# A change to a kernel

A Trainium2 kernel in Tile for eight cores. Each change is traced through the code before it is run; then its result is given, and at the end why.

## The inputs

From the reference program:

~~~python
D_MODEL = 1024
BATCH = 1
SEQ = 2048
DEPTH = 1
N_META = 16
RWKV_WIDTH = D_MODEL // 2
HEAD_DIM = 64
RWKV_HEADS = RWKV_WIDTH // HEAD_DIM
W_LORA = 64
A_LORA = 64
G_LORA = 128
RWKV_PROJ = 3 * RWKV_WIDTH + W_LORA + A_LORA + G_LORA
RWKV_SPLITS = [RWKV_WIDTH, 2 * RWKV_WIDTH, 3 * RWKV_WIDTH, 3 * RWKV_WIDTH + W_LORA, 3 * RWKV_WIDTH + W_LORA + A_LORA]
GN_EPS = 64e-5
S5_WIDTH = D_MODEL // 2
S5_GROUP = 16
S5_GROUPS = S5_WIDTH // S5_GROUP
S5_STATE = 64
N_BRANCH = 2
PROJ_WIDTH = RWKV_PROJ + S5_WIDTH + N_BRANCH * D_MODEL
D_FF = 2816
CONV_W = 3
RMS_EPS = 1e-6
kernel_name = "rwkv7_s5_gated_hybrid_block"
~~~

The reference program's inputs, by name, type and shape, before any split over the cores:

~~~text
x: bfloat16 [1, 2048, 1024]
meta_tokens: bfloat16 [16, 1024]
norm_mix_pre: bfloat16 [1, 1024]
norm_mix_post: bfloat16 [1, 1024]
w_in: bfloat16 [1, 1024, 4352]
rwkv_shift_mu: bfloat16 [1, 1792]
rwkv_w0: bfloat16 [1, 512]
rwkv_w_up: bfloat16 [1, 64, 512]
rwkv_a0: bfloat16 [1, 512]
rwkv_a_up: bfloat16 [1, 64, 512]
rwkv_g_up: bfloat16 [1, 128, 512]
rwkv_k_k: bfloat16 [1, 512]
rwkv_k_a: bfloat16 [1, 512]
rwkv_r_k: bfloat16 [1, 8, 64]
rwkv_ln_gain: bfloat16 [1, 512]
rwkv_ln_bias: bfloat16 [1, 512]
rwkv_w_branch: bfloat16 [1, 512, 1024]
s5_lambda_re: bfloat16 [1, 32, 64]
s5_lambda_im: bfloat16 [1, 32, 64]
s5_log_dt: bfloat16 [1, 32]
s5_b_re: bfloat16 [1, 32, 64, 16]
s5_b_im: bfloat16 [1, 32, 64, 16]
s5_c_re: bfloat16 [1, 32, 16, 64]
s5_c_im: bfloat16 [1, 32, 16, 64]
s5_d: bfloat16 [1, 512]
s5_w_glu: bfloat16 [1, 512, 2048]
w_out: bfloat16 [1, 1024, 1024]
norm_ffn_pre: bfloat16 [1, 1024]
norm_ffn_post: bfloat16 [1, 1024]
ffn_w_up: bfloat16 [1, 1024, 5632]
ffn_conv_w: bfloat16 [1, 3, 2816]
ffn_conv_b: bfloat16 [1, 2816]
ffn_w_down: bfloat16 [1, 2816, 1024]
~~~

## The kernel

This version passes the check below. Parts that the changes do not touch are left out, as marked.

~~~python
import contextlib
import numpy as np
import ml_dtypes
from concourse import bass, mybir
from concourse.kernels.custom_comms.mesh import tile_mesh_allgather_device, tile_mesh_alltoall_device
F32 = mybir.dt.float32
BF = mybir.dt.bfloat16
ACT = mybir.ActivationFunctionType
OP = mybir.AluOpType
KAPPA = float(np.exp(-0.5) / 2)
NJ = 34
NC5 = 258
GROUPS = [list(range(8))]
DBG = None
def input_shard_spec():
    a = ("core_a", "core_b", "hbm")
    return {
        "s5_lambda_re": (None, a, None),
        "s5_lambda_im": (None, a, None),
        "s5_log_dt": (None, a),
        "s5_b_re": (None, a, None, None),
        "s5_b_im": (None, a, None, None),
        "s5_c_re": (None, a, None, None),
        "s5_c_im": (None, a, None, None),
        "s5_d": (None, a),
    }
def const_tables():
    p = np.arange(128)[:, None]
    f = np.arange(128)[None, :]
# ... lines 30 to 66 left out
def kernel(tc, ins, outs):
    nc = tc.nc
    V, S, G, T = nc.vector, nc.scalar, nc.gpsimd, nc.tensor
# ... lines 70 to 76 left out
    with es:
# ... lines 78 to 89 left out
        dp = es.enter_context(tc.tile_pool(name="dram", bufs=1, space=bass.MemoryType.DRAM))
        es.enter_context(nc.allow_low_precision(reason="bf16"))
        def ps(dt=F32, n=512):
            return pp.tile([128, n], dt, name="ps", tag="ps", bufs=5)
        def pf(dt=F32, n=512):
            return pp.tile([128, n], dt, name="pf", tag="pf", bufs=3)
        def dbg(name, ap):
            if DBG is not None:
                DBG(nc, name, ap)
        x = ins["x"][0]
        xm = [n1.tile([128, 1024], BF, name="xm%d" % i) for i in range(2)]
        xb = n1.tile([17, 2, 1024], BF, name="xb")
        xh = n1.tile([17, 1024], BF, name="xh")
        idb = cp.tile([128, 128], BF, name="idb")
        tb = cp.tile([128, tab_np.shape[1]], BF, name="tb")
        st = cp.tile([128, stab_np.shape[1]], F32, name="st")
# ... lines 106 to 111 left out
        C = {n: tb[:, 128 * i:128 * i + 128] for i, n in enumerate(names)}
        SC = {n: st[:, i:i + 1] for i, n in enumerate(sn)}
        o_ = len(sn)
        PW = st[:, o_:o_ + 36]
# ... lines 116 to 120 left out
        w8 = {}
        def wload(name, dram_ap, nk, cols, eng=None):
            t = wp.tile([128, 4096], BF, name="w8", tag="w8", bufs=4)
            v = t[:, 0:nk * cols].rearrange("p (k c) -> p k c", k=nk)
            (eng or nc.sync).dma_start(out=v, in_=dram_ap.rearrange("(k p) c -> p k c", p=128))
            w8[name] = v
            return v
        w_in = ins["w_in"][0]
        rows0 = cp.tile([128, 128], BF, name="rows0")
        rows1 = cp.tile([128, 128], BF, name="rows1")
# ... lines 131 to 146 left out
        ones = cp.tile([128, 128], BF, name="ones")
        V.memset(ones[:], 1.0)
        wup = cp.tile([128, 512], BF, name="wup")
        aup = cp.tile([128, 512], BF, name="aup")
        gup = cp.tile([128, 512], BF, name="gup")
# ... lines 152 to 163 left out
        PD = cp.tile([128, 40], F32, name="PD")
# ... lines 165 to 168 left out
        hnT = ap_.tile([128, 8, 273], BF, name="hnT")
        hT = ap_.tile([128, 8, 258], BF, name="hT")
        ss = n1.tile([128, 3], F32, name="ss")
        V.memset(ss[:], 1.0)
        wrm = n1.tile([128, 1], F32, name="wrm")
        S.activation(wrm[:], PD[:, 30:31], ACT.Sqrt)
        hns = [n1.tile([128, 1024], BF, name="hn%d" % i) for i in range(3)]
        slot = (pidv + 7) // 8
        V.tensor_copy(xh[:], xb[:, bass.ds(slot, 1), :].rearrange("p o f -> p (o f)"))
        tiles = [(xm[0], 128, 17), (xm[1], 128, 145), (xh, 17, 0)]
# ... lines 179 to 191 left out
        P0 = cp.tile([128, 128], F32, name="P0")
        pt = pf(BF, 1024)
        T.transpose(pt[:, 0:128], rows0[:], ident)
        V.tensor_copy(P0[:], pt[:, 0:128])
        def par(nm, i):
            return P0[:, off[nm] + i:off[nm] + i + 1]
        for i, k1 in ((0, 8), (2, 8), (1, 4)):
# ... lines 199 to 209 left out
        Cmat = cp.tile([128, 128], BF, name="Cmat")
        V.scalar_tensor_tensor(Cmat[:], C["blk"], -1.0 / 64, ident, OP.mult, OP.add)
        blk2 = cp.tile([128, 2], BF, name="blk2")
        V.tensor_copy(blk2[:], C["blk"].rearrange("p (h x) -> p h x", x=64)[:, :, 0])
        zer = cp.tile([128, 128], BF, name="zer")
        V.memset(zer[:], 0.0)
        def proj(w, m, c0=0, c1=273, ps=ps):
            pt = ps()
            for k in range(8):
                T.matmul(pt[:, 0:c1 - c0], w[:, k, 128 * m:128 * m + 128], hnT[:, k, c0:c1], start=k == 0, stop=k == 7)
            return pt
        def shift(pt, mi, out, n=272):
            q = tp.tile([128, 272], F32, name="q")
            S.activation(q[:, 0:n], pt[:, 1:1 + n], ACT.Copy, scale=PD[:, mi:mi + 1])
            V.scalar_tensor_tensor(out, pt[:, 0:n], par("mu", mi), q[:, 0:n], OP.mult, OP.add)
        zb1 = n1.tile([128, 2], F32, name="zb1")
# ... lines 226 to 228 left out
        wa = rp.tile([128, 272], BF, name="wa")
        gd = rp.tile([128, 272], BF, name="gd")
# ... lines 231 to 237 left out
        SEG = [(0, 128, 0), (128, 128, 129), (256, 16, 258)]
        thw = pr.tile([128, 4, 275], F32, name="thw", tag="fA")
        G.memset(thw[:], 0.0)
        rst = pr.tile([128, 4, 275], F32, name="rst", tag="fB")
# ... lines 242 to 244 left out
        tha = pr.tile([128, 4, 272], BF, name="tha")
# ... lines 246 to 254 left out
        cw = pr.tile([128, 4, 275], F32, name="cw")
        V.tensor_tensor_scan(cw.rearrange("p m t -> p (m t)"), rst.rearrange("p m t -> p (m t)"), thw.rearrange("p m t -> p (m t)"), 0.0, OP.mult, OP.add)
        Ew = pr.tile([128, 4, 275], F32, name="Ew", tag="fB")
        Ei = pr.tile([128, 4, 275], F32, name="Ei", tag="fA")
# ... lines 259 to 262 left out
        kr_ = pr.tile([128, 4, 272], BF, name="kr_")
        vv = rp.tile([128, 4, 272], BF, name="vv")
        rr = pr.tile([128, 4, 272], BF, name="rr")
        for m in range(4):
            shift(proj(w8["k"], m), 4 + m, kr_[:, m, :])
        kkn = pr.tile([128, 4, 272], BF, name="kkn")
        kst = ps()
        for m in range(4):
            sq = pr.tile([128, 272], BF, name="kksq", bufs=4)
# ... lines 272 to 274 left out
        nr = pr.tile([128, 24], F32, name="nr")
        S.activation(nr[:], kst[:, 0:24], ACT.Sqrt)
        V.tensor_scalar(nr[:], nr[:], 1e-12, None, OP.max)
        nrb = pr.tile([128, 24], BF, name="nrb")
# ... lines 279 to 288 left out
        kp = pr.tile([128, 4, 272], BF, name="kp")
        bb = pr.tile([128, 4, 272], BF, name="bb")
# ... lines 291 to 300 left out
        AR, BK, RT, BKH = [], [], [], []
        dec = rp.tile([128, 2, 4], F32, name="dec")
        for ci, (t0, L, q0) in enumerate(SEG):
            ar = rp.tile([128, 4, 2, L], BF, name="ar%d" % ci)
            bk = rp.tile([128, 4, 2, L], BF, name="bk%d" % ci)
# ... lines 306 to 311 left out
            rt = rp.tile([128, 4, L], BF, name="rt%d" % ci)
            G.tensor_tensor(rt[:], ar[:, :, 1, :], C["drow"][:, 0:L].unsqueeze(1).to_broadcast([128, 4, L]), OP.mult)
            RT.append(rt)
            if ci < 2:
                V.tensor_copy(dec[:, ci, :], Ew[:, :, q0 + 128])
                bh = rp.tile([128, 4, 2, 128], BF, name="bh%d" % ci)
# ... lines 318 to 334 left out
        P1 = cp.tile([128, 128], F32, name="P1")
# ... lines 336 to 338 left out
        us = s5p.tile([128, 4, 8, NJ], BF, name="us", tag="s1")
# ... lines 340 to 342 left out
        u_d = dp.tile([512, 272], BF, name="u_d")
        nc.sync.dma_start(out=u_d.rearrange("(m p) x -> p m x", p=128), in_=us.rearrange("p m s j -> p m (s j)"))
        U5 = s5p.tile([128, 32, NJ], BF, name="U5", tag="s2")
# ... lines 346 to 349 left out
        UA = s5p.tile([128, 8, 4, NJ], BF, name="UA", tag="s3")
        tile_mesh_alltoall_device(tc, UA.rearrange("p r g j -> p r (g j)"), U5.rearrange("p (r g) j -> p r (g j)", g=4), replica_groups=GROUPS)
        s5_params(nc, tc, sx, s5p, n1, pf, C, ident)
        bon = rp.tile([128, 4, 258], BF, name="bon")
        for m in range(4):
            rk = tp.tile([128, 258], BF, name="rkp", tag="b1", bufs=4)
# ... lines 356 to 364 left out
        ch = e_ch.enter_context(tc.sbuf_pool(name="chain", bufs=1, side="right", reuse_waits="tile"))
        RPT = rp.tile([128, 4, 272], BF, name="RPT")
        YL = rp.tile([128, 4, 272], F32, name="YL")
        EX = rp.tile([128, 4, 128], BF, name="EX")
        gg = rp.tile([128, 4, 258], BF, name="gg")
        PHI = [None, rp.tile([128, 4, 128], BF, name="phi1"), rp.tile([128, 4, 128], BF, name="phi2")]
        PSI = [None, rp.tile([128, 4, 128], BF, name="psi1"), rp.tile([128, 4, 128], BF, name="psi2")]
        def solve(ci, L, heads, tt, tn, res):
            H = len(heads)
            W = H * L
            Nb = ch.tile([128, H, L], BF, name="Nb" + tn)
            for e in sorted({e for e, _ in heads}):
                hs = [(i, p) for i, (ee, p) in enumerate(heads) if ee == e]
                sl = slice(64 * e, 64 * e + 64)
                if L == 128:
                    for i, p in hs:
                        pt = ps()
                        T.matmul(pt[:, 0:256], BK[ci][sl, p, 0, :], AR[ci][sl, p].rearrange("p a t -> p (a t)"), start=True, stop=True)
                        T.matmul(pt[:, 256:512], BK[ci][sl, p, 1, :], AR[ci][sl, p].rearrange("p a t -> p (a t)"), start=True, stop=True)
                        V.tensor_tensor(tt[:, i, :], pt[:, :], mask512, OP.mult)
                else:
                    pt = ps()
                    for i, p in hs:
                        o = 4 * L * p
                        T.matmul(pt[0:L, o:o + 2 * L], BK[ci][sl, p, 0, :], AR[ci][sl, p].rearrange("p a t -> p (a t)"), start=True, stop=True)
                        T.matmul(pt[0:L, o + 2 * L:o + 4 * L], BK[ci][sl, p, 1, :], AR[ci][sl, p].rearrange("p a t -> p (a t)"), start=True, stop=True)
                    for i, p in hs:
                        o = 4 * L * p
                        V.tensor_tensor(tt[0:L, i, :].rearrange("p (a t) -> p a t", a=4), pt[0:L, o:o + 4 * L].rearrange("p (a t) -> p a t", a=4),
                                        mask512[0:L].rearrange("p (a t) -> p a t", a=4)[:, :, 0:L], OP.mult)
                if L < 128:
                    pn = ps()
                    for i, p in hs:
                        T.matmul(pn[0:L, L * p:L * p + L], AR[ci][sl, p, 0, :], BK[ci][sl, p, 0, :], start=True, stop=True)
                    i0 = hs[0][0]
                    V.tensor_tensor(Nb[0:L, i0:i0 + 4, :], pn[0:L, 0:4 * L].rearrange("p (a t) -> p a t", a=4), C["mn"][0:L, 0:L].unsqueeze(1).to_broadcast([L, 4, L]), OP.mult)
            if L == 128:
                pn = ps(BF, 1024)
                for i in range(H):
                    T.transpose(pn[:, 128 * i:128 * i + 128], tt[:, i, 0:128], ident)
                S.copy(Nb[:], pn[:, 0:512].rearrange("p (a t) -> p a t", a=4))
            def mk(nm):
                return C[nm][0:L, 0:L].unsqueeze(1).to_broadcast([L, H, L])
            idm = mk("ident")
            Q = ch.tile([128, H, L], BF, name="Q" + tn, bufs=2)
            Tm = ch.tile([128, H, L], BF, name="T" + tn, bufs=2)
            V.tensor_tensor(Q[0:L], tt[0:L, :, 0:L], mk("l1u"), OP.mult)
            V.tensor_tensor(Q[0:L], Q[0:L], idm, OP.add)
            if L == 128:
                pn = ps(BF, 1024)
                for i in range(H):
                    T.transpose(pn[:, 128 * i:128 * i + 128], Q[:, i, :], ident)
                S.copy(Tm[:], pn[:, 0:512].rearrange("p (a t) -> p a t", a=4))
            else:
                G.tensor_tensor(Tm[0:L], Nb[0:L], mk("l1"), OP.mult)
                G.tensor_tensor(Tm[0:L], Tm[0:L], idm, OP.add)
            M = ch.tile([128, H, L], BF, name="M" + tn)
            V.tensor_tensor(M[0:L], Nb[0:L], mk("l2"), OP.mult)
            yield
            nlev = 6 if L == 128 else 4
            for l in range(2, nlev + 1):
                pw_ = ps()
                for i in range(H):
                    T.matmul(pw_[0:L, L * i:L * i + L], M[0:L, i, :], Q[0:L, i, :], start=True, stop=True)
                if l < nlev:
                    M = ch.tile([128, H, L], BF, name="M" + tn)
                    (V if l == 2 else G).tensor_tensor(M[0:L], Nb[0:L], mk("l%d" % (l + 1)), OP.mult)
                W1 = ch.tile([128, H, L], BF, name="W1" + tn)
                S.copy(W1[0:L], pw_[0:L, 0:W].rearrange("p (a t) -> p a t", a=H))
                pq = ps()
                for i in range(H):
                    T.matmul(pq[0:L, L * i:L * i + L], Tm[0:L, i, :], W1[0:L, i, :], start=True, stop=True)
                Qn = ch.tile([128, H, L], BF, name="Q" + tn, bufs=2)
                V.tensor_tensor(Qn[0:L], pq[0:L, 0:W].rearrange("p (a t) -> p a t", a=H), Q[0:L], OP.add)
                Q = Qn
                if l < nlev:
                    ptm = ps()
                    T.matmul(ptm[0:L, 0:W], ident[0:L, 0:L], Tm[0:L].rearrange("p a t -> p (a t)"), start=True, stop=False)
                    for i in range(H):
                        T.matmul(ptm[0:L, L * i:L * i + L], W1[0:L, i, :], Tm[0:L, i, :], start=False, stop=i == H - 1)
                    Tn = ch.tile([128, H, L], BF, name="T" + tn, bufs=2)
                    S.copy(Tn[0:L], ptm[0:L, 0:W].rearrange("p (a t) -> p a t", a=H))
                    Tm = Tn
                elif L == 128:
                    ptm = ps()
                    for i in range(H):
                        T.matmul(ptm[0:64, 64 * i:64 * i + 64], W1[:, i, 0:64], Tm[:, i, 0:64], start=True, stop=True)
                    Tn = ch.tile([128, H, L], BF, name="T" + tn, bufs=2)
                    V.tensor_tensor(Tn[0:64, :, 0:64], ptm[0:64, 0:256].rearrange("p (a t) -> p a t", a=H), Tm[0:64, :, 0:64], OP.add)
                    Tm = Tn
                yield
            if L == 128:
                pw_ = ps()
                for i in range(H):
                    T.matmul(pw_[0:64, 64 * i:64 * i + 64], Nb[64:128, i, 0:64], Q[64:128, i, 64:128], start=True, stop=True)
                W1 = ch.tile([128, H, L], BF, name="W1" + tn)
                S.copy(W1[0:64, :, 0:64], pw_[0:64, 0:256].rearrange("p (a t) -> p a t", a=H))
                pq = ps()
                for i in range(H):
                    T.matmul(pq[0:64, 64 * i:64 * i + 64], Tm[0:64, i, 0:64], W1[0:64, i, 0:64], start=True, stop=True)
                V.tensor_copy(Q[0:64, :, 64:128], pq[0:64, 0:256].rearrange("p (a t) -> p a t", a=H))
            res.append(Q)
        def pre(ci):
            t0, L, q0 = SEG[ci]
            pt = pf(BF, 1024)
            for p in range(4):
                T.transpose(pt[0:L, 128 * p:128 * p + 128], AR[ci][:, p, 0, :], ident)
                T.transpose(pt[0:L, 512 + 128 * p:640 + 128 * p], vv[:, p, t0:t0 + L], ident)
            A2 = ch.tile([128, 2, 4, 128], BF, name="A2", bufs=2)
            Vt = ch.tile([128, 4, 128], BF, name="Vt", bufs=2)
            S.activation(A2[0:L, 0].rearrange("p a t -> p (a t)"), pt[0:L, 0:512], ACT.Copy, scale=SC["akt"][0:L])
            S.copy(Vt[0:L], pt[0:L, 512:1024].rearrange("p (a t) -> p a t", a=4))
            BH = dW = None
            if ci < 2:
                pt = pf(BF, 1024)
                for p in range(4):
                    for a in range(2):
                        T.transpose(pt[:, 256 * p + 128 * a:256 * p + 128 * a + 128], BKH[ci][:, p, a, :], ident)
                BH = ch.tile([128, 4, 2, 128], BF, name="BH", bufs=2)
                S.activation(BH.rearrange("p a b t -> p (a b t)"), pt[:, :], ACT.Copy, scale=SC["bkl"])
                dW = ch.tile([128, 4, 128], BF, name="dW", bufs=1)
                for p in range(4):
                    G.tensor_scalar(dW[:, p, :], ident, dec[:, ci, p:p + 1], float(np.exp(-KAPPA * 128)), OP.mult, OP.mult)
            return A2, Vt, BH, dW
        def tail(ci, opnd, tts, qf):
            t0, L, q0 = SEG[ci]
            W = 4 * L
            A2, Vt, BH, dW = opnd
            pv = ps()
            for p in range(4):
                for e in range(2):
                    T.matmul(pv[0:L, 128 * p + 64 * e:128 * p + 64 * e + 64], tts(e, p, 2), Vt[0:L, p, 64 * e:64 * e + 64], start=True, stop=True)
            S.copy(A2[0:L, 1], pv[0:L, :].rearrange("p (a t) -> p a t", a=4))
            U = ch.tile([128, 2, 4, 128], BF, name="U", bufs=2)
            for b in range(2):
                pu = ps()
                for pe in range(4):
                    p, e = 2 * b + pe // 2, pe % 2
                    T.matmul(pu[0:L, 128 * pe:128 * pe + 128], qf(e, p), A2[0:L, :, p, 64 * e:64 * e + 64], start=True, stop=True)
                o = U[0:L, :, 2 * b:2 * b + 2, :].rearrange("t u p (e v) -> t (p e) u v", e=2)
                i_ = pu[0:L, :].rearrange("t (q u v) -> t q u v", u=2, v=64)
                if b == 0:
                    S.copy(o, i_)
                else:
                    V.tensor_copy(o, i_)
            yield
            if ci < 2:
                pg = ps()
                for p in range(4):
                    T.matmul(pg[:, 128 * p:128 * p + 128], U[:, 0, p, :], BH[:, p, 0, :], start=True, stop=False)
                    T.matmul(pg[:, 128 * p:128 * p + 128], ident, dW[:, p, :], start=False, stop=True)
                GT = ch.tile([128, 4, 128], BF, name="GT")
                blkb = C["blk"].unsqueeze(1).to_broadcast([128, 4, 128])
                V.tensor_tensor(GT[:], pg.rearrange("p (a t) -> p a t", a=4), blkb, OP.mult)
                ph = ps()
                for p in range(4):
                    o = ph[:, 128 * p:128 * p + 128]
                    T.matmul(o, BH[:, p, 0, :], U[:, 1, p, :], start=True, stop=False)
                    T.matmul(o, BH[:, p, 1, :], Vt[:, p, :], start=False, stop=ci == 0)
                    if ci == 1:
                        T.matmul(o, GT[:, p, :], PSI[1][:, p, :], start=False, stop=True)
                V.tensor_tensor(PSI[ci + 1][:], ph.rearrange("p (a t) -> p a t", a=4), blkb, OP.mult)
                if ci == 1:
                    for e in range(2):
                        sl = slice(64 * e, 64 * e + 64)
                        S.copy(EX[sl, :, 64:128], ph[sl].rearrange("p (a t) -> p a t", a=4)[:, :, 64 * e:64 * e + 64])
                    pf_ = ps()
                    for p in range(4):
                        T.matmul(pf_[:, 128 * p:128 * p + 128], PHI[1][:, p, :], GT[:, p, :], start=True, stop=True)
                    for e in range(2):
                        sl = slice(64 * e, 64 * e + 64)
                        (V.tensor_copy if e else S.copy)(EX[sl, :, 0:64], pf_[sl].rearrange("p (a t) -> p a t", a=4)[:, :, 64 * e:64 * e + 64])
                    tile_mesh_allgather_device(tc, EXA, EX.rearrange("p a b -> p (a b)"), "R p f -> S p R f", replica_groups=GROUPS, stream="rk")
                pf_ = ps()
                for p in range(4):
                    o = pf_[:, 128 * p:128 * p + 128]
                    if ci == 0:
                        T.matmul(o, BH[:, p, 0, :], U[:, 0, p, :], start=True, stop=False)
                        T.matmul(o, ident, dW[:, p, :], start=False, stop=True)
                    else:
                        T.matmul(o, GT[:, p, :], PHI[1][:, p, :], start=True, stop=True)
                if ci == 0:
                    V.tensor_tensor(PHI[1][:], pf_.rearrange("p (a t) -> p a t", a=4), blkb, OP.mult)
                else:
                    S.copy(PHI[2][:], pf_.rearrange("p (a t) -> p a t", a=4))
            yield
            pr_ = ps()
            for p in range(4):
                for e in range(2):
                    T.matmul(pr_[64 * e:64 * e + 64, L * p:L * p + L], U[0:L, 0, p, 64 * e:64 * e + 64], tts(e, p, 1), start=True, stop=True)
            if ci == 0:
                V.tensor_tensor(RPT[:, :, 0:L], pr_[:, 0:W].rearrange("p (a t) -> p a t", a=4), RT[ci][:], OP.add)
            else:
                RH = ch.tile([128, 4, L], BF, name="RH%d" % ci)
                V.tensor_tensor(RH[:], pr_[:, 0:W].rearrange("p (a t) -> p a t", a=4), RT[ci][:], OP.add)
            py = ps()
            for p in range(4):
                for e in range(2):
                    o = py[64 * e:64 * e + 64, L * p:L * p + L]
                    T.matmul(o, U[0:L, 1, p, 64 * e:64 * e + 64], tts(e, p, 1), start=True, stop=False)
                    T.matmul(o, Vt[0:L, p, 64 * e:64 * e + 64], tts(e, p, 3), start=False, stop=ci == 0)
                if ci > 0:
                    T.matmul(py[:, L * p:L * p + L], PSI[ci][:, p, :], RH[:, p, :], start=False, stop=True)
            if ci > 0:
                pz = ps()
                for p in range(4):
                    T.matmul(pz[:, L * p:L * p + L], PHI[ci][:, p, :], RH[:, p, :], start=True, stop=True)
                S.copy(RPT[:, :, t0:t0 + L], pz[:, 0:W].rearrange("p (a t) -> p a t", a=4))
            S.copy(YL[:, :, t0:t0 + L], py[:, 0:W].rearrange("p (a t) -> p a t", a=4))
        def weave(gens, stagger=1):
            live = list(gens)
            started = 1
            while live:
                for g in live[:started]:
                    if next(g, StopIteration) is StopIteration:
                        live.remove(g)
                        started -= 1
                started = min(len(live), max(started, 0) + stagger)
        EXt = wp.tile([128, 4096], BF, name="EXA", tag="w8", bufs=4)
        EXA = EXt.rearrange("p (r f) -> p r f", r=8)
        tt_, Q_ = {}, {}
        gens = []
        for ci in range(2):
            for e in range(2):
                tt_[ci, e] = ch.tile([128, 4, 512], BF, name="tt%d_%d" % (ci, e))
                Q_[ci, e] = []
                gens.append(solve(ci, 128, [(e, p) for p in range(4)], tt_[ci, e], "%d%d" % (ci, e), Q_[ci, e]))
        ttt = ch.tile([128, 8, 64], BF, name="ttt")
        Qt = []
        gens.append(solve(2, 16, [(e, p) for e in range(2) for p in range(4)], ttt, "t", Qt))
        weave(gens)
        def acc(ci):
            if ci < 2:
                return (lambda e, p, i: tt_[ci, e][:, p, 128 * i:128 * i + 128]), (lambda e, p: Q_[ci, e][0][:, p, :])
            return (lambda e, p, i: ttt[0:16, 4 * e + p, 16 * i:16 * i + 16]), (lambda e, p: Qt[0][0:16, 4 * e + p, :])
        weave([tail(ci, pre(ci), *acc(ci)) for ci in range(3)])
        dbg("EX", EX)
        dbg("YL", YL)
        wload("g3", w_in[:, 3840:4352], 8, 512)
        wload("glu1", ins["s5_w_glu"][0][:, 1024:2048], 4, 1024)
        wload("glu0", ins["s5_w_glu"][0][:, 0:1024], 4, 1024)
        y5 = s5_main(nc, tc, s5p, tp, pf, C, UA, sx, dbg)
        y_d = dp.tile([512, 272], BF, name="y_d")
        y5v = y5.rearrange("p r g j -> p (r g) j")
        for t_ in range(8):
            (nc.sync if t_ % 2 else nc.gpsimd).dma_start(out=y_d.rearrange("(g h) (t j) -> t h g j", h=16, t=8)[t_], in_=y5v[16 * t_:16 * t_ + 16])
        yT = ap_.tile([128, 4, 272], BF, name="yT")
        nc.sync.dma_start(out=yT[:], in_=y_d.rearrange("(m p) x -> p m x", p=128))
        dbg("yT", yT)
        for m in range(4):
            pt = pf()
            T.matmul(pt[:, 0:258], gup[:, 128 * m:128 * m + 128], gd[:, 14:272], start=True, stop=True)
            S.copy(gg[:, m, :], pt[:, 0:258])
        gates = ap_.tile([128, 16, 258], BF, name="gates")
        for b in range(4):
            for m in range(4):
                pt = proj(w8["g%d" % b], m, 15, 273, pf)
                S.activation(gates[:, 4 * b + m, :], pt[:, 0:258], ACT.Tanh, scale=0.5)
            gs = 0.5 if b < 2 else 0.25
            G.tensor_scalar(gates[:, 4 * b:4 * b + 4], gates[:, 4 * b:4 * b + 4], gs, gs, OP.mult, OP.add)
        def tokstat(pt, col, a, n, first, last):
            for i, c in enumerate(TOK3):
                T.matmul(pt[:, 3 * col + i:3 * col + i + 1], a[:, c:c + 128], ones[:, 0:1], start=False, stop=last and i == 2)
        TOK3 = (2, 130, 0)
        BACK3 = ((2, 0, 128), (130, 0, 128), (0, 0, 2))
        shh = cp.tile([128, 3], F32, name="shh")
        hst = pf()
        T.matmul(hst[:, 0:3], zer[:], zer[:, 0:3], start=True, stop=False)
        for m in range(8):
            sq = tp.tile([128, 258], BF, name="hsq", tag="b1", bufs=4)
            G.tensor_tensor(sq[:], hT[:, m, :], hT[:, m, :], OP.mult)
            tokstat(hst, 0, sq, 258, False, m == 7)
        V.tensor_copy(shh[:], hst[:, 0:3])
        SALL = po.tile([128, 8, 4, 64], BF, name="SALL")
        V.memset(SALL[:, 0], 0.0)
        SBD = po.tile([128, 4, 128], BF, name="SBD")
        V.memset(SBD[:], 0.0)
        EXv = EXA.rearrange("p r (a b) -> p r a b", a=4)
        V.tensor_copy(SALL[:, 1], EXv[:, 0, :, 64:128])
        for j in range(1, 7):
            pt = [ps(), ps()]
            T.matmul(pt[1][64:128, 0:256], ident[64:128, 64:128], EXv[64:128, j, :, 64:128], start=True, stop=False)
            for e in range(2):
                sl = slice(64 * e, 64 * e + 64)
                for p in range(4):
                    T.matmul(pt[e][sl, 64 * p:64 * p + 64], EXv[sl, j, p, 0:64], SALL[sl, j, p, :], start=e == 0, stop=e == 0 or p == 3)
            V.tensor_tensor(SALL[0:64, j + 1], pt[0][0:64, 0:256].rearrange("p (a b) -> p a b", a=4), EXv[0:64, j, :, 64:128], OP.add)
            S.copy(SALL[64:128, j + 1], pt[1][64:128, 0:256].rearrange("p (a b) -> p a b", a=4))
        for e in range(2):
            V.tensor_copy(SBD[64 * e:64 * e + 64, :, 64 * e:64 * e + 64], SALL[64 * e:64 * e + 64, bass.ds(pidv, 1), :, :].rearrange("p o a b -> p (o a) b"))
        dbg("SALL", SALL)
        for m in range(8):
            pa, pb = pf(), pf()
            for k in range(4):
                T.matmul(pb[:, 0:272], w8["glu1"][:, k, 128 * m:128 * m + 128], yT[:, k, :], start=k == 0, stop=k == 3)
            for k in range(4):
                T.matmul(pa[:, 0:272], w8["glu0"][:, k, 128 * m:128 * m + 128], yT[:, k, :], start=k == 0, stop=k == 3)
            th = tp.tile([128, 272], F32, name="thg")
            S.activation(th[:], pb[:, 0:272], ACT.Tanh, scale=0.5)
            zg = tp.tile([128, 272], BF, name="zg")
            V.scalar_tensor_tensor(zg.rearrange("p (j t) -> p t j", t=8), th.rearrange("p (t j) -> p t j", t=8), 1.0, pa[:, 0:272].rearrange("p (t j) -> p t j", t=8), OP.add, OP.mult)
            G.tensor_tensor(gates[:, 8 + m, :], zg[:, 14:272], gates[:, 8 + m, :], OP.mult)
        dbg("mixb", gates)
        yg = po.tile([128, 4, 258], BF, name="yg")
        gst = ps()
        for m in range(4):
            pt = ps()
            T.matmul(pt[:, 0:258], SBD[:, m, :], RPT[:, m, 14:272], start=True, stop=True)
            y_ = tp.tile([128, 258], BF, name="y_", tag="b1", bufs=4)
            V.tensor_tensor(y_[:], pt[:, 0:258], YL[:, m, 14:272], OP.add)
            if m == 0:
                dbg("y0", y_)
            pc_ = ps()
            T.matmul(pc_[:, 0:258], Cmat[:], y_[:], start=True, stop=True)
            sq = tp.tile([128, 258], BF, name="ysq", tag="b1", bufs=4)
            S.activation(sq[:], pc_[:, 0:258], ACT.Square)
            for i, c in enumerate(TOK3):
                T.matmul(gst[:, 8 * i + 2 * m:8 * i + 2 * m + 2], sq[:, c:c + 128], blk2[:], start=True, stop=True)
            V.tensor_copy(RPT[:, m, 14:272], pc_[:, 0:258])
        gr = po.tile([128, 24], F32, name="gr")
        grb = po.tile([128, 24], BF, name="grb")
        S.activation(gr[:], gst[:, 0:24], ACT.Sqrt, bias=epsg, scale=1.0 / 64)
        V.reciprocal(gr[:], gr[:])
        V.tensor_copy(grb[:], gr[:])
        for m in range(4):
            pt = ps()
            for i, (c, t0, n) in enumerate(BACK3):
                for e in range(2):
                    T.matmul(pt[64 * e:64 * e + 64, c:c + n], grb[:, 8 * i + 2 * m + e:8 * i + 2 * m + e + 1].to_broadcast([128, 64]), ident[:, t0:t0 + n], start=True, stop=True)
            yn = tp.tile([128, 258], BF, name="yn", tag="b1", bufs=4)
            V.scalar_tensor_tensor(yn[:], RPT[:, m, 14:272], par("lg", m), pt[:, 0:258], OP.mult, OP.mult)
            V.scalar_tensor_tensor(yn[:], yn[:], par("lb", m), bon[:, m, :], OP.add, OP.add)
            V.tensor_tensor(yg[:, m, :], yn[:], gg[:, m, :], OP.mult)
        dbg("yg", yg)
        wload("wbr", ins["rwkv_w_branch"][0], 4, 1024)
        for m in range(8):
            pt = ps()
            for k in range(4):
                T.matmul(pt[:, 0:258], w8["wbr"][:, k, 128 * m:128 * m + 128], yg[:, k, :], start=k == 0, stop=k == 3)
            V.tensor_tensor(gates[:, m, :], pt[:, 0:258], gates[:, m, :], OP.mult)
            V.tensor_tensor(gates[:, m, :], gates[:, m, :], gates[:, 8 + m, :], OP.add)
        mixi = gates
        e_ch.close()
        e_rp.close()
        e_s5.close()
        e_po.close()
        r2 = contextlib.ExitStack()
        lp = r2.enter_context(tc.sbuf_pool(name="late", bufs=1, side="right", reuse_waits="tile"))
        wload("wo0", ins["w_out"][0][:, 0:512], 8, 512)
        wload("wo1", ins["w_out"][0][:, 512:1024], 8, 512)
        mg = lp.tile([128, 8, 258], BF, name="mg")
        mf = lp.tile([128, 8, 258], BF, name="mf")
        hg = lp.tile([128, 8, 258], BF, name="hg")
        for m in range(8):
            G.tensor_scalar(hg[:, m, :], hT[:, m, :], par("gfp", m), None, OP.mult)
        pgf = cp.tile([128, 8], F32, name="pgf")
        V.tensor_tensor(pgf[:], P0[:, off["gmp"]:off["gmp"] + 8], P0[:, off["gfp"]:off["gfp"] + 8], OP.mult)
        pst = ps()
        T.matmul(pst[:, 0:9], zer[:], zer[:, 0:9], start=True, stop=False)
        for m in range(8):
            pt = pf()
            for k in range(8):
                T.matmul(pt[:, 0:258], w8["wo%d" % (m // 4)][:, k, 128 * (m % 4):128 * (m % 4) + 128], mixi[:, k, :], start=k == 0, stop=k == 7)
            sq = lp.tile([128, 258], BF, name="sq1", bufs=2)
            S.activation(sq[:], pt[:, 0:258], ACT.Square)
            S.activation(mg[:, m, :], pt[:, 0:258], ACT.Copy, scale=par("gmp", m))
            S.activation(mf[:, m, :], pt[:, 0:258], ACT.Copy, scale=pgf[:, m:m + 1])
            sg = lp.tile([128, 258], BF, name="sg1", bufs=2)
            V.tensor_tensor(sg[:], mg[:, m, :], mg[:, m, :], OP.mult)
            sh = lp.tile([128, 258], BF, name="sh1", bufs=2)
            V.tensor_tensor(sh[:], mg[:, m, :], hT[:, m, :], OP.mult)
            tokstat(pst, 0, sq, 258, False, False)
            tokstat(pst, 1, sg, 258, False, False)
            tokstat(pst, 2, sh, 258, False, m == 7)
        r1 = lp.tile([128, 3], F32, name="r1")
        S.activation(r1[:], pst[:, 0:3], ACT.Sqrt, bias=eps6, scale=1.0 / 1024)
        V.reciprocal(r1[:], r1[:])
        r2_ = lp.tile([128, 3], F32, name="r2")
        V.tensor_tensor(r2_[:], r1[:], pst[:, 3:6], OP.mult)
        V.scalar_tensor_tensor(r2_[:], pst[:, 6:9], 2.0, r2_[:], OP.mult, OP.add)
        V.tensor_tensor(r2_[:], r2_[:], r1[:], OP.mult)
        V.tensor_tensor(r2_[:], r2_[:], shh[:], OP.add)
        V.tensor_scalar(r2_[:], r2_[:], 0.0, None, OP.max)
        S.activation(r2_[:], r2_[:], ACT.Sqrt, bias=eps6, scale=1.0 / 1024)
        V.reciprocal(r2_[:], r2_[:])
        rb = lp.tile([128, 2, 3], BF, name="rb")
        V.tensor_copy(rb[:, 0, :], r2_[:])
        V.tensor_tensor(rb[:, 1, :], r2_[:], r1[:], OP.mult)
        AB = lp.tile([128, 2, 258], BF, name="AB")
        for a in range(2):
            pt = ps()
            for i, (c, t0, n) in enumerate(BACK3):
                T.matmul(pt[:, c:c + n], rb[:, a, i:i + 1].to_broadcast([128, 128]), ident[:, t0:t0 + n], start=True, stop=True)
            (S.copy if a else V.tensor_copy)(AB[:, a, :], pt[:, 0:258])
        hf = lp.tile([128, 8, 258], BF, name="hf")
        for m in range(8):
            t2 = lp.tile([128, 258], BF, name="t2", bufs=2)
            V.tensor_tensor(t2[:], hg[:, m, :], AB[:, 0, :], OP.mult)
            V.tensor_tensor(hf[:, m, :], mf[:, m, :], AB[:, 1, :], OP.mult)
            V.tensor_tensor(hf[:, m, :], hf[:, m, :], t2[:], OP.add)
        dbg("hf", hf)
        wrm2 = lp.tile([128, 1], F32, name="wrm2")
        S.activation(wrm2[:], r2_[:, 0:1], ACT.Gelu_apprx_tanh)
        fup = ins["ffn_w_up"][0]
        act = lp.tile([128, 22, 256], BF, name="ffact")
        def cwv(w, m):
            return P1[:, 22 * w + m:22 * w + m + 1]
        for b in range(6):
            nm = 4 if b < 5 else 2
            wa_ = wload("ua", fup[:, 512 * b:512 * b + 128 * nm], 8, 128 * nm)
            wb_ = wload("ub", fup[:, 2816 + 512 * b:2816 + 512 * b + 128 * nm], 8, 128 * nm)
            for i in range(nm):
                m = 4 * b + i
                pa, pb = ps(), ps()
                for k in range(8):
                    T.matmul(pa[:, 0:258], wa_[:, k, 128 * i:128 * i + 128], hf[:, k, :], start=k == 0, stop=k == 7)
                for k in range(8):
                    T.matmul(pb[:, 0:256], wb_[:, k, 128 * i:128 * i + 128], hf[:, k, 2:258], start=k == 0, stop=k == 7)
                t1 = lp.tile([128, 256], F32, name="t1", bufs=2)
                S.activation(t1[:], pa[:, 2:258], ACT.Identity, scale=cwv(2, m), bias=cwv(3, m))
                V.scalar_tensor_tensor(t1[:], pa[:, 1:257], cwv(1, m), t1[:], OP.mult, OP.add)
                V.scalar_tensor_tensor(t1[:], pa[:, 0:256], cwv(0, m), t1[:], OP.mult, OP.add)
                S.activation(t1[:], t1[:], ACT.Gelu_apprx_tanh)
                V.tensor_tensor(act[:, m, :], pb[:, 0:256], t1[:], OP.mult)
        dbg("act", act)
        hres = lp.tile([128, 2, 1024], BF, name="hres")
        xr = lp.tile([128, 2, 1024], BF, name="xr")
        nc.sync.dma_start(out=xr[:], in_=x[bass.ds(pid * 256, 256), :].rearrange("(t p) f -> p t f", t=2))
        for t_ in range(2):
            pt = pf(BF, 1024)
            for k in range(8):
                T.transpose(pt[:, 128 * k:128 * k + 128], mg[:, k, 2 + 128 * t_:130 + 128 * t_], ident)
            V.scalar_tensor_tensor(hres[:, t_, :], pt[:, :], r1[:, t_:t_ + 1], xr[:, t_, :], OP.mult, OP.add)
        gfo = lp.tile([128, 1024], BF, name="gfo")
        nc.sync.dma_start(out=gfo[:], in_=ins["norm_ffn_post"][0:1, :].to_broadcast([128, 1024]))
        wd = []
        for b in range(6):
            nk = 4 if b < 5 else 2
            t = lp.tile([128, nk, 1024], BF, name="wd%d" % b)
            nc.sync.dma_start(out=t[:], in_=ins["ffn_w_down"][0][512 * b:512 * b + 128 * nk, :].rearrange("(k p) c -> p k c", p=128))
            wd.append(t)
        OG = lp.tile([128, 2, 8, 1024], BF, name="OG")
        out = outs[0][0]
        for t_ in range(2):
# ... lines 809 to 812 left out
            ss = tp.tile([128, 2], F32, name="ss2")
            for h in range(2):
                sq = lp.tile([128, 512], F32, name="sq", bufs=2)
# ... lines 816 to 819 left out
            fo = lp.tile([128, 1024], BF, name="fo", bufs=2)
            for h in range(2):
                sl = slice(512 * h, 512 * h + 512)
                tm = lp.tile([128, 512], F32, name="tm", bufs=2)
# ... lines 824 to 830 left out
def s5_load(nc, ins, cp):
    R = 4
    q = nc.gpsimd
    lr = cp.tile([R, 2, 64], BF, name="lr")
    li = cp.tile([R, 2, 64], BF, name="li")
    ld = cp.tile([128, R], BF, name="ld")
# ... lines 837 to 839 left out
    drow = cp.tile([R, 8, 16], BF, name="drow")
    q.dma_start(out=drow[:], in_=ins["s5_d"][0].rearrange("(g h) -> g h", h=16).unsqueeze(1).to_broadcast([R, 8, 16]))
    Br = cp.tile([128, 4, 16], BF, name="Br5")
    Bi = cp.tile([128, 4, 16], BF, name="Bi5")
# ... lines 844 to 847 left out
    for key in ("s5_c_re", "s5_c_im"):
        cl = cp.tile([64, 2, 64], BF, name="cl" + key)
# ... lines 850 to 852 left out
def s5_angles(nc, sx, sp, cp, ps, SC, PW, jrow, ident, zero):
    V, S, G, T = nc.vector, nc.scalar, nc.gpsimd, nc.tensor
    MAG = 12582912.0
    INV = 0.15915494309189535
    R = 4
    NI = 259
    def t4(name):
        return cp.tile([128, R], F32, name=name)
    def wrap(dst, src, n):
        V.tensor_scalar(n, src, MAG, MAG, OP.add, OP.subtract)
        V.tensor_tensor(dst, src, n, OP.subtract)
# ... lines 864 to 880 left out
    r8 = sp.tile([128, 4], F32, name="r8")
    S.activation(r8[:], xx[:], ACT.Exp, scale=8.0)
    mg = cp.tile([128, 4, 4, 9], F32, name="mg5")
# ... lines 884 to 886 left out
    NB = 8 * NI
    SA = sp.tile([128, NB + 144 + 12], F32, name="SA5")
    ang = SA
    rnd = [sp.tile([128, NB // 2], F32, name="rna5", tag="fa"), sp.tile([128, NB // 2 + 156], F32, name="rnb5", tag="fb")]
# ... lines 891 to 906 left out
def s5_tables(nc, sx, cp, zero):
    V, S = nc.vector, nc.scalar
    SA, arg, mg, ex, tx, rec, fli = [sx[k] for k in ("SA", "arg", "mg", "ex", "tx", "rec", "fli")]
    sn_, cs_, sh_ = sx["sins"]
    def t4(name):
        return cp.tile([128, 4], F32, name=name)
# ... lines 913 to 933 left out
def s5_params(nc, tc, sx, sp, cp, ps, C, ident):
    V, S, G, T = nc.vector, nc.scalar, nc.gpsimd, nc.tensor
    R = 4
    c4r, c4i, arg, Br, Bi, cls, drow = [sx[k] for k in ("cr", "ci", "arg", "Br", "Bi", "cls", "drow")]
    cBr = cp.tile([128, 4, 16], F32, name="cBr")
    cBi = cp.tile([128, 4, 16], F32, name="cBi")
    tb5 = cp.tile([128, 4, 16], F32, name="tb5")
# ... lines 941 to 948 left out
    EE = cp.tile([128, 4, 15, 16], BF, name="EE5")
    G.memset(EE[:], 0.0)
    e1 = cp.tile([128, 8, 16], F32, name="e15")
    e2 = cp.tile([128, 8, 16], F32, name="e25")
    Fq = cp.tile([128, 4, 9, 16], BF, name="Fq5")
    f1 = cp.tile([128, 9, 16], F32, name="f15")
    f2 = cp.tile([128, 9, 16], F32, name="f25")
    CT = []
    for key, cl in zip("ri", cls):
        pt = ps(BF, 1024)
        T.transpose(pt[:, 0:64], cl.rearrange("p a b -> p (a b)"), ident[0:64, 0:64])
        ct = cp.tile([128, 4, 16], F32, name="ct" + key)
# ... lines 961 to 969 left out
    dvf = cp.tile([128, 4], F32, name="dvf5")
# ... lines 971 to 973 left out
    SF = sp.tile([128, 4, 3, 128], BF, name="SF5")
# ... lines 975 to 985 left out
def s5_main(nc, tc, sp, tp, ps, C, UA, sx, dbg):
    V, S, G, T = nc.vector, nc.scalar, nc.gpsimd, nc.tensor
    SF, r8, co, si = sx["SF"], sx["r8"], sx["co"], sx["si"]
    N = NC5
    Xr = sp.tile([128, 4, N], BF, name="Xr", tag="s1")
    zin = sp.tile([128, 4, N + 1], F32, name="zin", tag="fa")
    zz = sp.tile([128, 4, N + 1], F32, name="zz", tag="fb")
    zb = sp.tile([128, 4, N], BF, name="zb", tag="s2")
    Xs = sp.tile([128, 4, N], BF, name="Xs", tag="s1")
    V.memset(zz[:, :, 0:1], 0.0)
    for g in range(4):
# ... lines 997 to 1003 left out
        w = tp.tile([128, N], F32, name="w5", tag="thg")
# ... lines 1005 to 1008 left out
    for g in range(4):
        p2 = ps()
        T.matmul(p2[:, 0:N], C["perm"], zb[:, g, :], start=True, stop=True)
        w = tp.tile([128, N], F32, name="w5", tag="thg")
# ... lines 1013 to 1015 left out
    SB = sp.tile([128, 8, 4, NJ], BF, name="SB", tag="s2")
# ... lines 1017 to 1024 left out
    y5 = sp.tile([128, 8, 4, NJ], BF, name="y5", tag="s3")
# ... lines 1026 to 1028 left out
~~~

## The check

Each version is built for the chip and then run in the instruction-level simulator with its race detector on. The run must end, and the outputs must be finite and agree with the reference within bounds. A version can fail by a data race, a semaphore race, a deadlock, NaN or inf, wrong values, a read of memory that it has not written, or a refusal by the build. The simulator fills memory that was never written with NaN and refuses most reads of bytes that still belong to an earlier tile. Tile gives a tile its slot at its first write; tiles of one tag take their slots in the order in which the code first writes them, while other ready work may be reordered; a deadlock over slots is found when the kernel is built.

## Change 1, to the kernel above

~~~diff
--- before.py
+++ after.py
@@ -571,7 +571,7 @@
                     T.matmul(pz[:, L * p:L * p + L], PHI[ci][:, p, :], RH[:, p, :], start=True, stop=True)
                 S.copy(RPT[:, :, t0:t0 + L], pz[:, 0:W].rearrange("p (a t) -> p a t", a=4))
             S.copy(YL[:, :, t0:t0 + L], py[:, 0:W].rearrange("p (a t) -> p a t", a=4))
-        def weave(gens, stagger=1):
+        def weave(gens, stagger=5):
             live = list(gens)
             started = 1
             while live:
~~~

### Trace

1. The diff has one hunk: the default `stagger` of `weave` goes from 1 to 5. Both calls, `weave(gens)` over five solves and `weave([tail(...) for ci in range(3)])`, use the default. No shape or index changes. Only the order of the code changes, and with it the order of first writes under the tags `ps`, `U`, `GT`, `RH*`, `Nb*`, `Q*`, `T*`, `M*` and `W1*`.

2. The loop by hand for the solves. `started = 1`, so round 1 advances solve 00 alone. Then `min(5, 1 + 5) = 5`, so round 2 advances all five. Before, `started` went 1, 2, 3, 4, 5. When a generator ends, `started` drops by one and `min(len(live), ...)` brings it back to every live generator. The slice `live[:started]` is a copy, so removal inside the loop skips nobody, and all generators run to the end.

3. Do the solves share anything that the new order could tangle? SBUF names end in `tn` ("00", "01", "10", "11", "t"), so each solve has its own tags. The shared tag is `ps` with `bufs=5`. Between two yields `pw_`, `pq` and `ptm` are written and copied out within the same step, and none is read after a `yield`. For example, `W1` is copied from `pw_` before `pq`, and `Qn` takes `pq` before the `yield`. `M` has one slot, but its new write stands after the `pw_` matmuls that read the old one. Each step needs only values of its own earlier steps. The first weave closes.

4. The tails by hand. There are three generators of three steps each (two yields).
Before: round 1 t0s1; round 2 t0s2, t1s1; round 3 t0s3, t1s2, t2s1; round 4 t1s3, t2s2; round 5 t2s3.
After: round 1 t0s1, then `started = min(3, 6) = 3`; round 2 t0s2, t1s1, t2s1; round 3 t0s3, t1s2, t2s2; round 4 t1s3, t2s3.
The move that matters: t2s1 now stands before t0s3, where earlier it stood after it.

5. Data order among the tails. t1s2 reads `PSI[1]` and `PHI[1]`, which t0s2 writes in round 2, so that holds. t2s3 reads `PSI[2]` and `PHI[2]` from t1s2 in round 3, which also holds. `EX` is written in t1s2 ahead of the allgather in the same step. No read precedes its writer.

6. Slots with two buffers: `A2`, `Vt`, `U`, `BH`. The list comprehension runs `pre(0)`, `pre(1)`, `pre(2)` before any tail body, since `pre(ci)` is an argument. `A2` of chunk 2 needs `A2` of chunk 0 free; its last read is the `pu` matmul in t0s1, which is still ahead of t2s1. That one is free in time. `BH` has just two tiles, and `dW` (one slot) of chunk 1 needs t0s2 only, while t1s1 does not read `dW`.

7. `Vt`: the third tile, written in `pre(2)` by `S.copy(Vt[0:L], ...)`, needs the slot of chunk 0. Where is `Vt` of chunk 0 last read? In t0s3: `T.matmul(o, Vt[0:L, p, ...], tts(e, p, 3), start=False, stop=ci == 0)`, into `py`. So `Vt2` cannot be written until the `py` matmuls of tail 0 are done.
The first work of t2s1 is `pv = ps()` and `T.matmul(pv[0:L, ...], tts(e, p, 2), Vt[0:L, ...])`. That matmul is the first write of `pv2`, and it reads `Vt2`.

8. Does the `ps` tag close a cycle? First writes of one tag go in code order. In the new order `pv2` (round 2) comes before `pr_` and `py` of tail 0 (round 3). Hence `py0` may not take a slot until `pv2` has been first written; `pv2` waits for `Vt2`; `Vt2` waits for the release of `Vt0`; `Vt0` is released only after the `py0` matmuls. That is a cycle. Free `ps` slots do not help, because the order and not the count blocks `py0`. Under the old order `py0` preceded `pv2`, so the chain ran straight.

9. `U` also has two slots: `U2`'s first write in t2s1 waits for `U0`, read in t0s3 by `pr_` and `py`. The two `pu` tiles could be written and held, leaving three of five `ps` slots for `pr_` and `py`, so `U` alone would not jam. `Vt` decides.

10. Weighing: operands, shapes and the arithmetic stay the same, and no unordered access appears. The cycle `pv2` → `Vt2` → `Vt0` release → `py0` → `pv2` does not depend on timing and is met while slots are assigned in the build. The forecast is a deadlock over slots found by the build.

Verdict before the run: it deadlocks (chance of passing: 4 in 100).

### Result

The version deadlocked.

~~~text
concourse.bass_interp.DeadlockException: Deadlock detected!
Tile Vt_1782 (needed by I-1784, InstTensorCopy from kernel.py::476) is waiting for a slot of tag 'Vt' (without tag= or offset=, a tile's tag is its name) of pool 'chain' (bufs=2); all of that tag's slots are held by Vt_1724, Vt_1753.
Tile w8_3047 (needed by I-3048, InstDMACopy from kernel.py::125) is waiting for a slot of tag 'w8' (without tag= or offset=, a tile's tag is its name) of pool 'w' (bufs=4); all of that tag's slots are held by EXA_907, w8_2694, w8_2759, w8_2761.
If the tiles on a line above must be live at the same time, raise bufs= for their tag or give some of them another tag.
Core 0, ins I-1863, InstMatmult from kernel.py::496 deadlocked waiting for instruction I-1784, InstTensorCopy from kernel.py::476 to complete in instruction I-1863
Core 0, ins I-1864, InstMatmult from kernel.py::496 deadlocked waiting for instruction I-1784, InstTensorCopy from kernel.py::476 to complete in instruction I-1864
Core 0, ins I-1864, InstMatmult from kernel.py::496 deadlocked waiting for instruction I-1863, InstMatmult from kernel.py::496 to start in instruction I-1864
Core 0, ins I-1865, InstMatmult from kernel.py::496 deadlocked waiting for instruction I-1863, InstMatmult from kernel.py::496 to start in instruction I-1865
Core 0, ins I-1866, InstMatmult from kernel.py::496 deadlocked waiting for instruction I-1864, InstMatmu
~~~

## Trying a fix

Steps 7 and 8 found it: `Vt_1782`, with two `Vt` slots held by `Vt_1724` and `Vt_1753`, is `Vt2`, and the `kernel.py::496` matmuls are likely `pv2`. The message is cut. Chunk 2 needs other storage; `M00`, equal in size, is dead after its solve.

~~~diff
--- before.py
+++ after.py
@@ -472,5 +472,5 @@
                 T.transpose(pt[0:L, 512 + 128 * p:640 + 128 * p], vv[:, p, t0:t0 + L], ident)
             A2 = ch.tile([128, 2, 4, 128], BF, name="A2", bufs=2)
-            Vt = ch.tile([128, 4, 128], BF, name="Vt", bufs=2)
+            Vt = ch.tile([128, 4, 128], BF, name="Vt", tag="M00" if ci == 2 else "Vt", bufs=1 if ci == 2 else 2)
             S.activation(A2[0:L, 0].rearrange("p a t -> p (a t)"), pt[0:L, 0:512], ACT.Copy, scale=SC["akt"][0:L])
             S.copy(Vt[0:L], pt[0:L, 512:1024].rearrange("p (a t) -> p a t", a=4))
~~~

`Vt2` now waits only for the last `M00` matmul of solve 00, which precedes every tail, so `pv2` no longer depends on `py0`. The pool does not grow. The remaining risk is `U2`: its two `pu` tiles may hold `ps` slots until `U0` is free, but three of five stay for `pr_` and `py`. `A2` frees after the `pu` matmuls of t0s1. The `w8` line should vanish as a consequence. A pass is likely. Chance of passing: 88 in 100.

The patched version passed the check.

The run confirms that the build now orders all instructions and that the outputs agree; the patched version was not run on a chip. It cures the fault and keeps `stagger=5` in both weaves. Chunk 2's `Vt` now waits for solve 00's reads of `M00`, all of which stand before the tails in the code. `bufs=3` for `Vt` is another place to mend, untested, with room not shown.

## Why change 1 failed

The rule that decides is that tiles of one tag get their first writes in code order, even when a later tile's own operands are ready and slots are free. It comes from the way Tile gives slots, and `weave` sets that code order for the shared tag `ps`. Before the change, `stagger=1` put tail 0's third step before tail 2's first, so `py` could free chunk 0's `Vt` without waiting for any tile of tail 2.

On a chip. The build stops while the instructions are being ordered, so no program exists and nothing reaches a chip.

The trace in hindsight. The forecast was right, and by the real cause. Step 8 decided it, on step 4's order and step 7's last read of chunk 0's `Vt`, and these hold. Step 1 is wrong in a detail that does not touch the verdict: of the tags it lists, only `ps` has its first writes reordered. `U` still goes by chunk 0, 1, 2, `GT` by 0, 1, and each of the other tags belongs to one generator.

The patched version keeps `stagger=5` for both weaves, so its pass bears out step 3 for the solves and step 9's conclusion that `U` alone does not jam the tails. The slot count in step 9 was not observed by itself. No second fault showed, and no step rested on left-out lines.

To carry over. When a change reorders interleaved generators, find for each tag with fewer slots than live tiles the last read that frees a slot, and check that no first write under another shared tag that depends on the new tile now stands in the code before the first write that this last read needs.
